# A change to a kernel

A Trainium2 kernel in raw Bass. Each change is traced through the code before it is run; then its result is given, and at the end why.

## The inputs

From the reference program:

~~~python
D_MODEL = 1024
BATCH = 1
SEQ = 1024
DEPTH = 2
N_MEM = 256
EPS = 1e-6
MLA_HEADS = 8
MLA_NOPE = 64
MLA_ROPE = 32
MLA_V = 64
MLA_Q_RANK = 256
MLA_KV_RANK = 128
ROPE_THETA = 10000.0
Q_BLOCK = 128
SSM_HEADS = 4
SSM_HEADDIM = 64
SSM_INNER = SSM_HEADS * SSM_HEADDIM
SSM_GROUPS = 2
SSM_STATE = 64
SSM_CONV = 4
SSM_CHUNK = 128
SSM_XBC = SSM_INNER + 2 * SSM_GROUPS * SSM_STATE
LRU_WIDTH = 256
LRU_BLOCKS = 4
LRU_BLOCK = LRU_WIDTH // LRU_BLOCKS
LRU_CONV = 4
LRU_C = 8.0
MEM_HEADS = 4
MEM_HEAD_DIM = D_MODEL // MEM_HEADS
D_FF = 4 * D_MODEL
MLA_OUT = MLA_HEADS * MLA_V
MIX_WIDTH = MLA_OUT + SSM_INNER + LRU_WIDTH
IN_SPLITS = (
    MLA_Q_RANK,
    MLA_KV_RANK,
    MLA_ROPE,
    SSM_INNER,
    SSM_INNER,
    SSM_GROUPS * SSM_STATE,
    SSM_GROUPS * SSM_STATE,
    SSM_HEADS,
    LRU_WIDTH,
    LRU_WIDTH,
)
D_IN_PROJ = sum(IN_SPLITS)
kernel_name = "hymba_mla_ssd_rglru_trunk"
~~~

The reference program's inputs, by name, type and shape:

~~~text
x: float32 [1, 1024, 1024]
mem: float32 [1, 256, 1024]
positions: int32 [1, 1024]
mix_norm_g: float32 [2, 1024]
w_in: float32 [2, 1024, 1700]
mla_q_norm_g: float32 [2, 256]
mla_kv_norm_g: float32 [2, 128]
mla_w_uq: float32 [2, 256, 768]
mla_w_ukv: float32 [2, 128, 1024]
mla_out_g: float32 [2, 512]
ssm_conv_w: float32 [2, 4, 512]
ssm_conv_b: float32 [2, 512]
ssm_dt_bias: float32 [2, 4]
ssm_a_log: float32 [2, 4]
ssm_d: float32 [2, 4]
ssm_norm_g: float32 [2, 256]
lru_conv_w: float32 [2, 4, 256]
lru_conv_b: float32 [2, 256]
lru_w_a: float32 [2, 4, 64, 64]
lru_b_a: float32 [2, 4, 64]
lru_w_i: float32 [2, 4, 64, 64]
lru_b_i: float32 [2, 4, 64]
lru_lambda: float32 [2, 256]
lru_out_g: float32 [2, 256]
w_out: float32 [2, 1024, 1024]
xattn_norm_g: float32 [2, 1024]
mem_norm_g: float32 [2, 1024]
w_mq: float32 [2, 1024, 1024]
w_mk: float32 [2, 1024, 1024]
w_mv: float32 [2, 1024, 1024]
w_mo: float32 [2, 1024, 1024]
mlp_norm_g: float32 [2, 1024]
w_mlp1: float32 [2, 1024, 4096]
w_mlp2: float32 [2, 4096, 1024]
final_norm_g: float32 [1024]
~~~

## The kernel

This version passes the check below. Parts that the changes do not touch are left out, as marked.

~~~python
from contextlib import ExitStack
import numpy as np
import concourse.bass as bass
from concourse import mybir
F32 = mybir.dt.float32
F32R = mybir.dt.float32r
I32 = mybir.dt.int32
BF16 = mybir.dt.bfloat16
ALU = mybir.AluOpType
ACT = mybir.ActivationFunctionType
AX = mybir.AxisListType
P = 128
DEPTH = 2
T = 1024
HT = 512
NBLK = T // P
D = 1024
DC = D // P
# ... lines 19 to 63 left out
def side_tasks():
    out = []
    for c in range(PAIRS):
# ... lines 67 to 75 left out
        for step, kind, i in plan:
            if kind == "RB" and i < 0:
                continue
# ... lines 79 to 82 left out
SIDE_NO = {(kind, i): n for n, (_, kind, i) in enumerate(SIDE)}
SHORT_BANKS = {0: 7, 1: 1, 2: 3, 3: 7, 4: 1, 5: 3}
SIDE_BANK = [SHORT_BANKS.get(step % (2 * NBLK), 7) if step < UNITS else 7 for step, _, _ in SIDE]
def last_in(bank, end):
    return max((no for no in range(end) if SIDE_BANK[no] == bank), default=None)
def sides_before(step):
    return sum(at < step for at, _, _ in SIDE)
# ... lines 90 to 92 left out
def act_reads(no):
    return sum(kind in BY_ACT for _, kind, _ in SIDE[:no + 1])
def dve_reads(no):
    return sum(kind in BY_DVE for _, kind, _ in SIDE[:no + 1])
# ... lines 97 to 123 left out
        self.eng, self.sem, self.n = eng, sem, 0
# ... lines 125 to 135 left out
def trunk(nc, xT, memT, posb, ropec, small, final_g, wt, wv, wh, lruw, outT):
    ctx = ExitStack()
    base = 16512
    K = 1024
    def at(name, offset, shape, dt=F32):
        return nc.alloc_sbuf_tensor_at(name, shape, dt, offset=base + offset, align_bytes=4)
    def sem(name):
        return ctx.enter_context(nc.semaphore(name))
    with ctx:
        A, B, RAW = 32 * K, 96 * K, 160 * K
# ... lines 146 to 148 left out
        CST = G2 + 8256
        x = at("x", 0, [P, DC, T])
        hA = at("hA", A, [P, 2, DC, T], F32R)
        hB = at("hB", B, [P, 2, DC, T], F32R)
        hT = at("hT", A, [P, 4, 2, 4, HT], F32R)
        hTf = at("hTf", A, [P, 4, 2, 4, HT])
        mu = [at(f"mu{j}", B + (4 * j + 2) * K, [P, HT]) for j in range(2)]
        qT = [[at(f"qT{c}{h}", A + (8 * c + 4 * h) * K, [P, T]) for h in range(2)] for c in range(2)]
        kT = [[at(f"kT{c}{h}", A + (16 + 8 * c + 4 * h) * K, [P, T]) for h in range(2)] for c in range(2)]
        y_mla = at("y_mla", A + 32 * K, [P, 4, T])
        v_tok = at("v_tok", A + 48 * K, [P, NBLK, HEADS * DV])
# ... lines 160 to 174 left out
        xv = at("xv", B + 40 * K, [P, 2, D])
        memg = at("memg", B + 48 * K, [P, 2, DC, NMEM], F32R)
        hAf = at("hAf", A, [P, 2, DC, T])
        xpT = [at("xpT", B + 48 * K, [P, 8, HT])[:, :, :], hAf[:, 1, :, HT:T]]
        mixed = hB[:, :, :, :].rearrange("p a k t -> p (a k) t")
        raw_early = at("raw_early", A, [P, 2, TILE])
        w_early = at("w_early", A + 16 * K, [P, 2, TILE], F32R)
# ... lines 182 to 220 left out
        ones = at("ones", o + 256, [P, 1])
# ... lines 222 to 233 left out
        ps = ctx.enter_context(nc.psum_tensor("ps", [P, 8, HT], F32))
# ... lines 235 to 243 left out
        fin_g = at("fin_g", CST + 1728, [P, DC])
        rc = at("rc", CST + 1760, [P, 3])
        att_h = at("att_h", o + 824, [P, NBLK, SH], F32R)
        cst_r = sem("constants_r")
        ld_p, cst, red_done, tab_done, pst = (
            sem(n) for n in ("ld_positions", "constants", "angles", "rope_table", "table_stored"))
        ld_x = [sem(f"ld_x{i}") for i in range(5)]
        X_GROUPS = ((0, 1), (1, 2), (2, 4), (4, 6), (6, 8))
# ... lines 252 to 257 stand in the diff
        ld_small, ld_wv, ld_lru, ld_rope, ld_mem = (
            sem(n) for n in ("ld_small", "ld_wv", "ld_lru", "ld_rope", "ld_mem"))
        ld_wh = [sem(f"ld_wh{i}") for i in range(2)]
        raw_ready = [sem(f"raw_ready{i}") for i in range(2)]
        raw_free = [sem(f"raw_free{i}") for i in range(2)]
        w_ready = [sem(f"w_ready{i}") for i in range(2)]
        t_ready = [sem(f"t_ready{i}") for i in range(2)]
        t_free = [sem(f"t_free{i}") for i in range(2)]
# ... lines 266 to 297 left out
        SCALE = 1.0 / float(np.sqrt(DQ))
# ... lines 299 to 306 left out
        def last_unit2(n):
            return n % 8, n // 8, 4 + n % 4
        def cols_of(half):
            return slice(half * HT, (half + 1) * HT)
# ... lines 311 to 315 left out
        with nc.Block() as block:
            @block.gpsimd
            def _(pool):
                pool.memset(ones[:, :], 1.0)
# ... lines 320 to 337 left out
                pool.tensor_copy(ones_r[:, :], ones[:, :]).then_inc(cst_r, 1)
                pool.tensor_copy(tri_gt_r[:, :], tri_gt[:, :]).then_inc(cst_r, 1)
            @block.scalar
            def _(act):
                act.wait_ge(cst, 2)
                act.wait_ge(cst_r, 2)
                act.activation(root[:, 0:1], ones[:, :], ACT.Copy)
            @block.tensor
            def _(pe):
# ... lines 347 to 349 left out
            def _(dve):
                dve.wait_ge(cst, 2)
                dve.wait_ge(cst_r, 2)
            for layer in range(DEPTH):
                first_layer, last_layer = layer == 0, layer == DEPTH - 1
                @block.sync
                def _(sp):
# ... lines 357 to 363 left out
                    if first_layer:
# ... lines 365 to 370 left out
                        for half in range(2):
                            rows, tokens = slice(half * NOPE, (half + 1) * NOPE), cols_of(half)
# ... lines 373 to 400 left out
                    for c in range(1, PAIRS):
# ... lines 402 to 404 left out
                        elif c == 2:
# ... lines 406 to 437 left out
                        sp.wait_ge(blk_free[i], here(blk_free[i], 2))
                        load_second(0, 1, j, i)
                    with sp.Fori(1, NFB) as b:
                        for h in range(2):
                            load_first(b, h, b * 4 + (2 * h - 1))
                            for j, i in enumerate(W2_BLK):
                                sp.wait_ge(blk_free[i], here(blk_free[i], b * 4 + 2 * h))
# ... lines 445 to 453 stand in the diff
                def _(pool):
                    if not first_layer:
                        pool.wait_ge(blk_free[1], here(blk_free[1], 0))
                    for s in range(2):
                        pool.sem_inc(raw_free[s], 1)
                    def split(r, s, used, n):
                        pool.wait_ge(raw_ready[s], here(raw_ready[s], r * 16 + 16))
                        pool.wait_ge(used, here(used, n))
                        pool.tensor_tensor(wsp[:, s, 0, :], raw[:, s, :], ones[:, 0:1].to_broadcast([P, TILE]),
# ... lines 463 to 483 left out
                    def ssd_inputs(h):
                        if h:
                            pool.wait_ge(side_ps, here(side_ps, SIDE_NO["EA", h - 1] + 1))
                        for part, a in enumerate((att_h, att_l)):
                            pool.tensor_tensor(aU[part][:, :, :], tri_le[:, :].unsqueeze(1).to_broadcast([P, SH, P]),
                                               a[:, h, :].bitcast(F32).unsqueeze(2).to_broadcast([P, SH, P]), ALU.mult)\
# ... lines 490 to 498 left out
                    def rope_add(head):
# ... lines 500 to 507 left out
                        pool.tensor_tensor(q[NOPE:DQ, :], q[NOPE:DQ, :], turned[NOPE:DQ, :], ALU.add).then_inc(q_rope, 1)
# ... lines 509 to 513 left out
                    def y_square(hf):
# ... lines 515 to 522 left out
                        pool.tensor_tensor(acc[:, cols], acc[:, cols], ysq[:, :], ALU.add).then_inc(y_acc, 1)
                    def split_early(s, dst):
                        pool.wait_ge(raw_ready[s], here(raw_ready[s], R_OUT * 16 + 16))
                        pool.tensor_tensor(dst[:, 0, :], raw_early[:, s, :], ones[:, 0:1].to_broadcast([P, TILE]),
# ... lines 527 to 587 left out
                    def split_op(i, slot, fill):
                        pool.tensor_tensor(ring[:, slot, 0, :], blk(i), ones[:, 0:1].to_broadcast([P, HT]),
# ... lines 590 to 606 left out
                    with pool.Fori(1, NFP) as f:
# ... lines 608 to 623 left out
                        sums(1, 2, 2, 3, ALU.add)
# ... lines 625 to 635 left out
                        pool.wait_ge(p_done, here(p_done, f * 7 - 4))
                        split_op(1, 2, f * 3 - 1)
                        pool.sem_inc(blk_free[1], 1)
                        for j, (done, fill) in enumerate(((5, f * 3), (6, f * 3), (7, f * 3), (4, f * 2))):
                            pool.wait_ge(blk_ready[W2_BLK[j]], here(blk_ready[W2_BLK[j]], f * 32 + 16))
                            pool.wait_ge(p_done, here(p_done, f * 7 - 7 + done))
                            split_op(W2_BLK[j], j, fill)
                            pool.sem_inc(blk_free[W2_BLK[j]], 1)
# ... lines 644 to 655 stand in the diff
                        w_hi = wsp[:, s, 0, :].rearrange("p (k m) -> p k m", m=width)
                        w_lo = wsp[:, s, 1, :].rearrange("p (k m) -> p k m", m=width)
                        n = min(cols, HT)
                        last = None
                        for at_k, k in list(enumerate(order or range(nk)))[part_of or slice(None)]:
                            if hooks:
                                hooks(at_k)
                            for w, part in ((w_hi, 0), (w_hi, 1), (w_lo, 0)):
# ... lines 664 to 678 left out
                    def means(i, src, bank):
                        pe.wait_ge(sum_ready, here(sum_ready, i + 1))
                        for half in range(2):
                            last = pe.matmul(ps[:, bank + half, :], ones[:, 0:1].to_broadcast([P, P]), src[:, cols_of(half)],
# ... lines 683 to 704 left out
                    def part_of_first(s, w_part, a, ready):
                        for k in range(DC):
# ... lines 707 to 709 left out
                            for half in range(2):
                                last = pe.matmul(ps[:, 2 * s + half, :], w, hA[:, a, k, cols_of(half)],
# ... lines 712 to 762 left out
                    for n in range(6):
                        if n < 2:
                            project_k(0, n, 4 + n).then_inc(ip_ps, 1)
                            continue
                        if n == 2:
                            pe.wait_ge(sp_v, here(sp_v, 3))
                        elif n == 4:
# ... lines 770 to 785 left out
                    def side(kind, i):
# ... lines 787 to 797 left out
                        elif kind == "K":
                            project_k(i // 2, i % 2, bank).then_inc(side_ps, 1)
                        elif kind == "EL":
                            pe.wait_ge(m_aU, here(m_aU, 2 * i + 2))
                            of_terms(tri_gt_r[:, :])
                        elif kind == "EA":
                            of_terms(ones_r[:, 0:1].to_broadcast([P, P]))
                        elif kind == "CB":
# ... lines 806 to 808 left out
                        elif kind == "TR":
# ... lines 810 to 812 left out
                        elif kind == "Y":
# ... lines 814 to 828 left out
                        else:
                            pe.wait_ge(r_inv, here(r_inv, i + 1))
                            for b in range(4):
                                for hh in range(2):
                                    last = pe.matmul(ps[hh * DV:(hh + 1) * DV, bank, b * P:(b + 1) * P],
                                                     rinv[:, hh, b:b + 1].to_broadcast([P, DV]),
# ... lines 835 to 873 left out
                    def qk_ready(n):
# ... lines 875 to 879 left out
                        elif n == 1:
                            pe.wait_ge(q_rope, here(q_rope, 2))
                        elif n % (2 * NBLK) == 0:
# ... lines 883 to 912 left out
                    for j, (src, bank) in enumerate(((sq, 4), (ss, 6), (acc, 0))):
# ... lines 914 to 918 left out
                        elif j == 2:
                            pe.wait_ge(s_exp, here(s_exp, UNITS))
                            pe.wait_ge(y_acc, here(y_acc, 2 * PAIRS))
                        for half in range(2):
                            last = pe.matmul(ps[:, bank + half, :], ones[:, 0:1].to_broadcast([P, P]), src[:, cols_of(half)],
# ... lines 924 to 954 left out
                    pe.matmul(ps[:, 6, 0:NMEM], ones[:, 0:1].to_broadcast([P, P]), rs[:, 0:NMEM],
# ... lines 956 to 1006 left out
                    for n, (kind, c) in enumerate(X_TILES):
                        if n == 1:
                            means(N_XA, ss, 6)
                        elif n == 2:
                            pe.wait_ge(mg_lo, here(mg_lo, 1))
                        elif n == 3:
# ... lines 1013 to 1038 left out
                    def xoutput(k):
# ... lines 1040 to 1042 left out
                        elif k >= DC + 2 or 2 <= k < DC:
# ... lines 1044 to 1068 left out
                    for s in range(2):
                        pe.wait_ge(w_ready[s], here(w_ready[s], R_MLP * 2 + 2))
                        pe.wait_ge(t_free[s], here(t_free[s], U_MLP + 1))
                        if s == 0:
# ... lines 1073 to 1075 left out
                            continue
                        w = wsp[:, s, :, :].rearrange("p a (k m) -> p a k m", m=P)
                        for half in range(2):
                            for k in range(DC):
                                for part, a in ((0, 0), (0, 1), (1, 0)):
                                    last = pe.matmul(ps[:, 2 + half, :], w[:, part, k, :], hB[:, a, k, cols_of(half)],
# ... lines 1082 to 1090 left out
                    def plain(rows, half):
                        return lambda a, k: hB[:, a, 4 * rows + k, cols_of(half)]
                    def summed(j):
                        return lambda a, k: hT[:, j, a, k, :]
                    def second_unit(n, place=unit2):
                        m, half, bank = place(n)
                        w = ring[:, m // 2, :, :].rearrange("p a (k m) -> p a k m", m=2 * P)
                        for k in range(2):
                            for part, h in ((0, hmh), (0, hml), (1, hmh)):
                                last = pe.matmul(ps[:, bank, :], w[:, part, k, (m % 2) * P:(m % 2 + 1) * P],
                                                 h[k][:, cols_of(half)],
# ... lines 1102 to 1132 left out
                    def pair_units(f):
                        for n in range(16):
# ... lines 1135 to 1137 left out
                            if n in (0, 2, 8):
                                pe.wait_ge(op_ready[unit2(n)[0] // 2], here(op_ready[unit2(n)[0] // 2], f * 6 + 2))
                            elif n == 10:
                                pe.wait_ge(op_ready[3], here(op_ready[3], f * 4 + 2))
                            second_unit(n)
                    with pe.Fori(1, NFP - 1 if last_layer else NFP) as f:
                        pair_products(f)
                        pair_units(f)
# ... lines 1146 to 1158 stand in the diff
                    for n in range(16):
                        if n in (0, 8):
                            pe.wait_ge(hm_lo, here(hm_lo, f * 4 + 2 + n // 4))
                        pe.wait_ge(x_add, here(x_add, f * 16 + (n - 3)))
                        if n in (0, 2, 4):
                            pe.wait_ge(op_ready[n // 2], here(op_ready[n // 2], f * 6 + 2))
# ... lines 1165 to 1171 stand in the diff
                def _(act):
                    link = Chain(act, cha)
                    link.restart()
                    def softplus_a(i, v, e, l):
                        act.wait_ge(sp_v, here(sp_v, 2 * i + 1))
                        link(act.activation(e, v, ACT.Abs))
                        link(act.activation(e, e, ACT.Exp, scale=-1.0))
                        act.activation(l, e, ACT.Ln, bias=ones[:, 0:1]).then_inc(sp_a, 1)
                    def log_mean(out, sums, width):
                        return act.activation(out, sums, ACT.Ln, bias=epsc[:, 0:1], scale=1.0 / width)
                    def rstd(out, sums, width):
                        link(log_mean(sums, sums, width))
                        return act.activation(out, sums, ACT.Exp, scale=-0.5)
                    def rstd_of(i, width, bank, out=None):
                        act.wait_ge(mean_ps, here(mean_ps, i + 1))
                        return rstd(banks(bank) if out is None else out, banks(bank), width)
                    act.wait_ge(ld_small, here(ld_small, 16))
                    if first_layer:
                        act.wait_ge(raw_ready[0], 16)
                        act.activation(wsp[:, 0, 0, :], raw[:, 0, :], ACT.Copy).then_inc(w_ready[0], 1)
                    else:
                        act.wait_ge(p_done, here(p_done, -1))
                    for k in range(DC):
# ... lines 1195 to 1198 left out
                        act.activation(hA[:, 0, k, :], x[:, k, :], ACT.Copy, scale=g("mix_g", k)).then_inc(h_hi, 1)
                    for k in range(DC):
                        if k >= 2:
                            act.wait_ge(sq_used, here(sq_used, k - 1))
                        elif k == 0 and not first_layer:
                            act.wait_ge(u_done, here(u_done, 0))
                        act.activation((sq, rs)[k % 2][:, :], x[:, k, :], ACT.Square).then_inc(sq_ready, 1)
                    link(act.activation(aneg[:, :], g("a_log", 0, SH), ACT.Exp))
                    softplus_a(0, spt[:, 0, :], spt[:, 1, :], c8[:, 0, :])
                    rstd_of(N_MIX, D, 6, rs[:, :]).then_inc(bc_done, 1)
# ... lines 1209 to 1214 left out
                    for bank in (4, 6):
                        act.activation(banks(bank), banks(bank), ACT.Exp, scale=-0.5).then_inc(norm_done, 1)
# ... lines 1217 to 1219 left out
                    def lru_act(ch):
# ... lines 1221 to 1227 left out
                        link(act.activation(lr[:, 2, :], lr[:, 0, :], ACT.Exp, scale=c8[:, 1, ch:ch + 1]))
                        act.activation(lr[:, 0, :], lr[:, 0, :], ACT.Tanh, scale=c8[:, 0, ch:ch + 1]).then_inc(lru_a, 1)
# ... lines 1230 to 1245 left out
                    def keep_k(c, half, bank, done):
                        cols = slice(half * HT, (half + 1) * HT)
                        for hh in range(2):
                            ins = act.activation(kT[c % 2][hh][0:NOPE, cols], ps[hh * NOPE:(hh + 1) * NOPE, bank, :], ACT.Copy)
                            if hh or done is ip_a:
                                ins.then_inc(done, 1)
                    def keep_q(head, half, bank, done):
                        cols = slice(half * HT, (half + 1) * HT)
                        act.activation(qT[(head // 2) % 2][head % 2][0:NOPE, cols], ps[0:NOPE, bank, :], ACT.Copy,
                                       scale=SCALE).then_inc(done, 1)
                    for n in range(6):
# ... lines 1257 to 1261 left out
                        if n == 1:
                            act.wait_ge(k_rot, here(k_rot, 1))
                            for hh in range(2):
                                act.activation(kT[0][hh][NOPE:DQ, :], ss[NOPE:DQ, :], ACT.Copy).then_inc(k_rope, 1)
                    smooth(3)
                    for b in range(NBLK):
                        act.wait_ge(v_ps, here(v_ps, b + 1))
                        act.activation(v_tok[:, b, :], ps[:, V_BANK[b], :], ACT.Copy).then_inc(v_done, 1)
                    def probs(n):
# ... lines 1271 to 1274 left out
                        act.activation(prob[:, n % 2, 0:w], banks(2 * (n % 2))[:, 0:w], ACT.Exp,
                                       bias=stat(nmx, n), accum_out=stat(esum, n)).then_inc(s_exp, 1)
                    def side_act(kind, i):
# ... lines 1278 to 1282 left out
                        elif kind == "K":
                            keep_k(i // 2, i % 2, bank, side_a)
                        elif kind == "EL":
# ... lines 1286 to 1288 left out
                            act.activation(EL[:, :, :].rearrange("p h t -> p (h t)"), ps[:, bank, :], ACT.Exp).then_inc(side_a, 1)
                        elif kind == "EA":
                            if i:
                                act.wait_ge(m_st, here(m_st, i))
                            act.activation(EA[:, :, :].rearrange("p h t -> p (h t)"), ps[:, bank, :], ACT.Exp).then_inc(side_a, 1)
                        else:
                            if i:
                                act.wait_ge(y_done, here(y_done, i))
                            act.activation(rbs[:, :], ps[:, bank, :], ACT.Copy).then_inc(side_a, 1)
                    def keep_probs_T(n):
# ... lines 1299 to 1301 left out
                        for part, j0 in enumerate(range(0, i + 1, 4)):
# ... lines 1303 to 1305 left out
                            act.activation(probT[hh][:, j0:j0 + w, (i % 2) * P:(i % 2 + 1) * P],
                                           ps[:, 4 + m % 2, 0:w * P].rearrange("p (j t) -> p j t", t=P),
                                           ACT.Copy).then_inc(pt_sb, 1)
# ... lines 1309 to 1327 left out
                    def mix_scale(j):
                        act.activation(logs[j], logs[j], ACT.Exp, scale=-0.5).then_inc(mix_rstd, 1)
                    def mix_high(n, src):
                        act.wait_ge(mix_n, here(mix_n, n + 1))
                        act.activation(mixed[:, MIX_SLOT[0][MIX_ORDER[2 + n]], :], src, ACT.Copy).then_inc(mix_hi, 1)
# ... lines 1333 to 1340 left out
                    def residual_act(i, u, hdst, gain, done):
                        for s in range(2):
                            m = i * 2 + s
                            act.wait_ge(t_free[s], here(t_free[s], i + u + 2))
                            act.activation(hdst[:, 0, m, :],
                                           x[:, m, :], ACT.Copy,
                                           scale=g(gain, m)).then_inc(h_hi, 1)
# ... lines 1348 to 1350 left out
                    for i in range(DC // 2):
# ... lines 1352 to 1357 left out
                        elif i == 1:
                            act.wait_ge(mem_col, here(mem_col, 1))
                            rstd(ps[:, 6, 0:NMEM], ps[:, 6, 0:NMEM], D).then_inc(mem_rstd, 1)
                    act.wait_ge(mg_v, here(mg_v, 1))
                    act.activation(memg[:, 0, :, :], mem_s[:, :, :], ACT.Copy).then_inc(mg_hi, 1)
                    def high(n):
# ... lines 1364 to 1366 left out
                        act.activation(wsp[:, s, 0, :], raw[:, s, :], ACT.Copy).then_inc(w_ready[s], 1)
                    rstd_of(N_XA, D, 6, rs[:, :]).then_inc(bc_done, 1)
                    high(2)
                    high(3)
                    for n, (kind, c) in enumerate(X_TILES):
                        if 2 <= n < len(X_TILES) - 2:
                            high(n + 2)
                        if kind == "k":
                            act.wait_ge(x_done, here(x_done, n + 1))
                            act.activation(xk[:, c, :], ps[:, 4 + c % 2, 0:NMEM], ACT.Copy).then_inc(xk_done, 1)
                        elif kind == "v" and c % 4 == 3:
                            act.wait_ge(x_done, here(x_done, n + 1))
                            act.activation(xv[:, :, (c // 4) * HT:(c // 4 + 1) * HT], ps[:, 6:8, :], ACT.Copy)\
                                .then_inc(mv_done, 1)
                    def xexp(i):
                        act.wait_ge(xs_max, here(xs_max, i + 1))
                        for hd in range(XH):
                            ins = act.activation(xprob[:, i % 2, hd, :],
                                                 ps[:, 2 * (i % 2) + hd // 2, (hd % 2) * NMEM:(hd % 2 + 1) * NMEM],
                                                 ACT.Exp, bias=nmx[:, i % 2, hd:hd + 1], scale=XSCALE,
                                                 accum_out=rsum[:, i % 2, hd:hd + 1])
                        ins.then_inc(xs_exp, 1)
                    def xout_hi(k):
                        n, c = k // DC, k % DC
                        act.wait_ge(xo_ps, here(xo_ps, k + 1))
                        act.activation(hA[:, 0, c, n * HT:(n + 1) * HT], ps[:, 6 + k % 2 if k < DC else 4 + k % 4, :],
                                       ACT.Copy).then_inc(xo_hi, 1)
                    xexp(0)
                    xexp(1)
                    for i in range(NBLK):
                        act.wait_ge(xpt_ps, here(xpt_ps, i + 1))
                        act.activation(xpT[i // 4][:, :, (i % 4) * P:(i % 4 + 1) * P], banks(4).rearrange("p (c t) -> p c t", t=P),
                                       ACT.Copy).then_inc(xpt_sb, 1)
# ... lines 1400 to 1408 left out
                    for k in range(4):
                        act.activation(hTf[:, 0, 1, k, :], x[:, k, HT:T], ACT.Copy, scale=g("mlp_g", k)).then_inc(ty, 1)
                    def high_sums(k, part=slice(0, 4)):
                        for n, j in list(enumerate((2, 0, 1, 3)))[part]:
                            act.wait_ge(tv, here(tv, 4 * k + n + 1))
                            act.activation(hT[:, j, 0, k, :], hTf[:, j, 1, k, :], ACT.Copy).then_inc(thi, 1)
                    high_sums(0)
                    rstd_of(N_MLP, D, 4, rs[:, :]).then_inc(bc_done, 1)
                    high_sums(1)
                    high_sums(2, slice(0, 2))
                    def hidden_hi(n, bank, k, half):
# ... lines 1420 to 1423 left out
                        act.activation(hmh[k][:, cols_of(half)], t, ACT.Copy).then_inc(hm_hi, 1)
# ... lines 1425 to 1427 left out
                    hidden_hi(4, 3, 1, 1)
                    high_sums(3)
                    with act.Fori(1, NFP) as f:
                        act.wait_ge(p_done, here(p_done, f * 7 - 6))
                        act.activation(mu[0][:, :], ps[:, 0, :], ACT.Copy).then_inc(p1_kept, 1)
                        act.wait_ge(u_done, here(u_done, f * 16))
                        for n, (bank, k, half) in enumerate(((1, 0, 0), (2, 1, 0), (3, 1, 1), (1, 0, 1))):
                            hidden_hi(f * 4 + (n + 1), bank, k, half)
                    if last_layer:
                        def fin_roots(half):
# ... lines 1438 to 1450 stand in the diff
                    link.restart()
                    def first_credits():
                        for s in range(2):
                            dve.sem_inc(t_free[s], 1)
                    def softplus_v(i, out, v, e, l):
                        dve.wait_ge(sp_a, here(sp_a, i + 1))
                        n = out.shape[-1]
                        at_t = lr[:, 2, :]
                        u, w = (at_t[:, 128:128 + n], at_t[:, 192:192 + n])
                        link(dve.tensor_scalar(u, e, 1.0, None, ALU.add))
                        link(dve.tensor_scalar(w, u, -1.0, None, ALU.add))
# ... lines 1462 to 1464 left out
                        link(dve.tensor_tensor(w, w, l, ALU.add))
                        link(dve.scalar_tensor_tensor(out, v, 0.0, w, ALU.max, ALU.add))
# ... lines 1467 to 1477 left out
                    dve.tensor_tensor(ss[:, :], sq[:, :], rs[:, :], ALU.add).then_inc(sq_used, 2)
                    for k in range(2, DC):
                        dve.wait_ge(sq_used, here(sq_used, k))
                        dve.wait_ge(sq_ready, here(sq_ready, k + 1))
                        dve.tensor_tensor(ss[:, :], ss[:, :], (sq, rs)[k % 2][:, :], ALU.add).then_inc(sq_used, 1)
# ... lines 1483 to 1486 left out
                    if first_layer:
# ... lines 1488 to 1490 left out
                        link(dve.tensor_scalar(turn[:, :], ang[:, :], float(1 / (2 * np.pi)), rc[:, 1:2], ALU.mult, ALU.add))
                        link(dve.tensor_scalar(turn[:, :], turn[:, :], 12582912.0, None, ALU.add))
                        link(dve.tensor_scalar(turn[:, :], turn[:, :], -12582912.0, None, ALU.add))
                        link(dve.scalar_tensor_tensor(red[:, :], turn[:, :], -TWO_PI[0], ang[:, :], ALU.mult, ALU.add))
                        link(dve.scalar_tensor_tensor(red[:, :], turn[:, :], -TWO_PI[1], red[:, :], ALU.mult, ALU.add))
                        link(dve.scalar_tensor_tensor(red[:, :], turn[:, :], -TWO_PI[2], red[:, :], ALU.mult, ALU.add))
                        link(dve.tensor_scalar(red[:, :], red[:, :], rc[:, 2:3], None, ALU.add))
# ... lines 1498 to 1507 left out
                    def conv(t, out, w, b):
                        take(t, stage[:, 3:3 + T])
                        link(dve.tensor_scalar(out, stage[:, 3:3 + T], w[3], b, ALU.mult, ALU.add))
                        for k in (2, 1, 0):
                            ins = dve.scalar_tensor_tensor(out, stage[:, k:k + T], w[k], out, ALU.mult, ALU.add)
# ... lines 1513 to 1520 left out
                    link(dve.tensor_tensor(sq[:, :], sq[:, :], lr[:, 0, :], ALU.add))
# ... lines 1522 to 1538 left out
                    link(dve.tensor_tensor(ss[NOPE:DQ, :], ss[NOPE:DQ, :], q_tmp[NOPE:DQ, :], ALU.add))
# ... lines 1540 to 1552 left out
                    def lru_dve(ch):
# ... lines 1554 to 1556 left out
                        link(dve.scalar_tensor_tensor(d_, d_, 1.0, r_, ALU.add, ALU.mult))
# ... lines 1558 to 1561 left out
                        link(dve.tensor_tensor_scan(d_, a_, i_, 0.0, ALU.mult, ALU.add))
# ... lines 1563 to 1571 left out
                    link(dve.tensor_tensor(sq[:, :], sq[:, :], lr[:, 3, :], ALU.add))
# ... lines 1573 to 1580 left out
                    link(dve.tensor_tensor(v3, ps[:, 6, 0:256].rearrange("p (b c) -> p b c", c=32)[:, :, 0:SH],
                                           g("dt_b", 0, SH).unsqueeze(1).to_broadcast([P, NBLK, SH]), ALU.add))
# ... lines 1583 to 1585 left out
                    link(dve.tensor_tensor(att[:, :, :], dtt[:, :, :],
                                           aneg[:, :].unsqueeze(1).to_broadcast([P, NBLK, SH]), ALU.mult))
# ... lines 1588 to 1617 left out
                    def side_dve(kind, h):
                        no = SIDE_NO[kind, h]
                        bank = SIDE_BANK[no]
                        if kind == "CB":
                            dve.wait_ge(side_a, here(side_a, act_reads(SIDE_NO["EA", h])))
                            dve.wait_ge(m_cz, here(m_cz, 2 * h + 3))
                            dve.tensor_tensor(ce[:, :, :, :], cz[:, :, :].unsqueeze(2).to_broadcast([P, SG, 2, P]),
# ... lines 1625 to 1628 left out
                        elif kind == "CB":
                            dve.tensor_tensor(cbm[:, :, :], ps[:, bank, 0:2 * P].rearrange("p (g t) -> p g t", g=SG),
                                              tri_le[:, :].unsqueeze(1).to_broadcast([P, SG, P]), ALU.mult).then_inc(side_v, 1)
                            dve.wait_ge(side_v, here(side_v, dve_reads(no)))
                            dve.tensor_tensor(sw[:, :, :, :], cbm[:, :, :].unsqueeze(2).to_broadcast([P, SG, 2, P]),
                                              EL[:, :, :].rearrange("p (g a) t -> p g a t", g=SG), ALU.mult).then_inc(m_sw, 1)
                        elif kind == "TR":
                            link(dve.tensor_tensor(xd[:, :, :], ps[:, bank, 0:2 * P].rearrange("p (h d) -> p h d", h=SH),
                                                   dtt[:, h, :].unsqueeze(2).to_broadcast([P, SH, SP_]), ALU.mult))
                            dve.tensor_copy(bt[:, :], ps[:, bank, 2 * P:3 * P]).then_inc(side_v, 1)
                            dve.tensor_tensor(xdd[:, :, :], xd[:, :, :], EL[:, :, P - 1:P].to_broadcast([P, SH, SP_]),
                                              ALU.mult).then_inc(m_xd, 1)
                        else:
                            for gr in range(SG):
                                rows = slice(gr * SN, (gr + 1) * SN)
                                for hh in range(2):
                                    dve.scalar_tensor_tensor(state[rows, hh, :], state[rows, hh, :],
                                                             EA[rows, 2 * gr + hh, P - 1:P],
                                                             ps[rows, bank, 2 * P + hh * SP_:2 * P + (hh + 1) * SP_],
                                                             ALU.mult, ALU.add)
                            for gr in range(SG):
                                cols = slice(h * P, (h + 1) * P)
                                ins = dve.scalar_tensor_tensor(xs_s[:, gr, cols], xs_s[:, gr, cols], g("d_skip", gr),
                                                               ps[:, bank, gr * P:(gr + 1) * P], ALU.mult, ALU.add)
# ... lines 1653 to 1684 left out
                    dve.tensor_tensor(acc[:, HT:T], acc[:, HT:T], ysq[:, :], ALU.add).then_inc(y_acc, 1)
# ... lines 1686 to 1707 left out
                    def residual(i, u, hdst, gain, done):
                        for s in range(2):
# ... lines 1710 to 1712 left out
                            dve.tensor_tensor(xm, banks(2 * s), xm, ALU.add).then_inc(t_free[s], 1)
# ... lines 1714 to 1719 left out
                            dve.tensor_tensor(ss[:, :], ss[:, :], sq[:, :], ALU.add).then_inc(sq_used, 1)
                            dve.wait_ge(sq_used, here(sq_used, m + done + 1))
                    link(dve.memset(ss[:, :], 0.0))
                    for i in range(DC // 2):
                        residual(i, U_OUT, hA, "xattn_g", DC)
                        if i == 0:
                            dve.wait_ge(mem_sq, here(mem_sq, 2))
                            link(dve.tensor_tensor(rs[:, :], rs[:, :], banks(4), ALU.add))
                            link(dve.tensor_tensor(rs[:, 0:HT], rs[:, 0:HT], rs[:, HT:T], ALU.add))
                            dve.tensor_tensor(rs[:, 0:NMEM], rs[:, 0:NMEM], rs[:, NMEM:HT], ALU.add).then_inc(mem_sum, 1)
                        elif i == 1:
# ... lines 1731 to 1754 left out
                    def xnorm(i):
                        dve.wait_ge(xs_exp, here(xs_exp, i + 1))
                        link(dve.reciprocal(rinv[:, i % 2, :], rsum[:, i % 2, :]))
                        dve.tensor_tensor(xprob[:, i % 2, :, :], xprob[:, i % 2, :, :],
                                          rinv[:, i % 2, :].unsqueeze(2).to_broadcast([P, XH, NMEM]), ALU.mult)                            .then_inc(xp_n, 1)
# ... lines 1760 to 1778 left out
                    def sum_of(k, n):
                        t1, t2, t3, t4 = (hTf[:, j, 1, k, :] for j in range(4))
                        a, b, c, t, op = ((k + 4, 1, t1, t3, ALU.subtract), (k, 0, t1, t1, ALU.subtract),
                                          (k + 4, 1, t1, t2, ALU.add), (k + 4, 0, t2, t4, ALU.subtract))[n]
                        if n == 0:
                            dve.wait_ge(ty, here(ty, k + 1))
                        elif n >= 2:
# ... lines 1786 to 1792 left out
                    def hidden(bank, half):
                        t = ps[:, bank, :]
                        dve.scalar_tensor_tensor(t, t, 0.0, rs[:, cols_of(half)], ALU.max, ALU.mult).then_inc(hm_t, 1)
                    def hidden_lo(n, bank, k, half):
                        dve.wait_ge(hm_hi, here(hm_hi, n))
                        dve.tensor_tensor(hml[k][:, cols_of(half)], ps[:, bank, :], hmh[k][:, cols_of(half)].bitcast(F32),
                                          ALU.subtract).then_inc(hm_lo, 1)
                    def accumulate(n, units, place=unit2):
                        m, half, bank = place(n)
                        dve.wait_ge(u_done, here(u_done, units))
                        xm = x[:, m, cols_of(half)]
                        dve.tensor_tensor(xm, ps[:, bank, :], xm, ALU.add).then_inc(x_add, 1)
# ... lines 1805 to 1817 left out
                    for n in range(16):
# ... lines 1819 to 1821 left out
                        elif 9 <= n < 13:
# ... lines 1823 to 1826 left out
                    def pair_combines(f):
# ... lines 1828 to 1835 left out
                        combine(ps[:, 1, :], mu[0], 1, ALU.add)
# ... lines 1837 to 1840 left out
                        combine(mu[0][:, :], mu[0], 3, ALU.add)
                        products(5)
                        combined(2)
                        combine(mu[1][:, :], mu[0], 0, ALU.add)
                        combined(3)
                        combine(ps[:, 2, :], mu[1], 2, ALU.add)
# ... lines 1847 to 1855 left out
                        combine(ps[:, 1, :], mu[0], 1, ALU.add)
# ... lines 1857 to 1867 left out
                    if not last_layer:
                        accumulate(0, f * 16 + 1)
                        hidden_lo(f * 4 + 4, 1, 0, 1)
                        first_credits()
                        dve.wait_ge(ld_small, here(ld_small, 16, layer + 1))
                        for n in range(1, 16):
                            accumulate(n, f * 16 + (n + 1))
                            if n in (9, 11, 13):
                                mix_lows(layer + 1, [(n - 9) // 2])
                        mix_lows(layer + 1, range(3, DC))
                        return
                    def scale(half, m):
                        out = x[:, m, cols_of(half)]
                        dve.scalar_tensor_tensor(out, out, fin_g[:, m:m + 1], ps[:, half, :], ALU.mult, ALU.mult)\
                            .then_inc(fin_out, 1)
                    dve.wait_ge(fin_ld, 16)
                    for n in range(16):
# ... lines 1885 to 1899 stand in the diff
    L, k, m = w.shape
    t = w.reshape(L, k // rows, rows // P, P, m // cols, cols).transpose(0, 1, 4, 3, 2, 5)
    return t.reshape(L, -1, P, TILE)
def kernel(**inputs):
    import numpy as _np
    import concourse.bacc as _bacc
    from concourse import mybir as _mybir
    from concourse.bass_utils import run_bass_kernel_spmd as _run
# ... lines 1908 to 1958 left out
    small = _np.concatenate([parts[n] for n, _ in _SMALL], axis=2)
# ... lines 1960 to 1971 left out
    return _np.ascontiguousarray(got.transpose(2, 1, 0).reshape(1, T, D))
~~~

## The check

Each version is built for the chip and then run in the instruction-level simulator with its race detector on. The run must end, and the outputs must be finite and agree with the reference within bounds. A version can fail by a data race, a semaphore race, a deadlock, NaN or inf, wrong values, a read of memory that it has not written, or a refusal by the build. The simulator fills memory that was never written with NaN and refuses most reads of bytes that still belong to an earlier tile. The race detector takes semaphore waits and drains, with what follows from them, as order. Queue order serves between TensorE's matmuls and transposes, except in the row-tile case below; on another engine it does not order a compute instruction's write after an earlier compute instruction's read, whatever the distance. It also counts as data races, when nothing orders them, two engines on one PSUM bank and 32-partition quadrant, reads included; two matmuls from different row tiles of one tiling mode into one bank and quadrant; and two Pool instructions in which different Q7 cores both read or both write the same 16 partitions, the cores being counted from each operand's start partition. A wait on an engine's compute instruction covers its earlier compute instructions. Most reads of SBUF or PSUM bytes last written under another tensor's name are refused, padding included.

## Change 1, to the kernel above

~~~diff
--- before.py
+++ after.py
@@ -252,6 +252,10 @@
         x_group = (0, 1, 2, 2, 3, 3, 4, 4)
         fsq = at("fsq", A, [P, 2, DC, HT])
         fsum = at("fsum", A + 32 * K, [P, 2, HT])
+        fpart = at("fpart", A + 36 * K, [P, HT])
+        fin_r = at("fin_r", A + 38 * K, [P, HT])
+        xg = at("xg", A + 42 * K, [P, 2, HT])
+        fin_addv, fin_xg, fin_copy, fin_outp = (sem(n) for n in ("fin_addv", "fin_xg", "fin_copy", "fin_outp"))
         fin_ld, fin_sq, fin_add, fin_col, fin_rstd, fin_out, fin_st = (
             sem(n) for n in ("fin_ld", "fin_sq", "fin_add", "fin_col", "fin_rstd", "fin_out", "fin_st"))
         mem_sq, mem_sum, mem_col, mem_rstd = (sem(n) for n in ("mem_sq", "mem_sum", "mem_col", "mem_rstd"))
@@ -445,9 +449,11 @@
                                 load_second(b, h, j, i)
                     if last_layer:
                         sp.dma_start(fin_g[:, :], final_g).then_inc(fin_ld, 16)
-                        for n in range(16):
-                            sp.wait_ge(fin_out, n + 1)
-                            m, half, _ = last_unit2(n)
+                        scaled = {0: 0, 1: 0}
+                        for half, m in [(0, m) for m in range(DC)] + [(1, m) for m in (2, 3, 0, 4, 5, 6, 1, 7)]:
+                            by_pool = half and m < 2
+                            scaled[by_pool] += 1
+                            sp.wait_ge(fin_outp if by_pool else fin_out, scaled[by_pool])
                             sp.dma_start(outT[:, m, cols_of(half)], x[:, m, cols_of(half)]).then_inc(fin_st, 16)
                         sp.wait_ge(fin_st, 16 * 16)
                 @block.gpsimd
@@ -644,12 +650,16 @@
                     if last_layer:
                         n = 0
                         for half in range(2):
-                            for m in range(1, DC - half):
+                            for m in range(1, 5):
                                 pool.wait_ge(fin_sq, 8 * half + m + 1)
                                 n += 1
                                 pool.tensor_tensor(fsum[:, half, :], fsq[:, half, 0, :] if m == 1 else fsum[:, half, :],
                                                    fsq[:, half, m, :], ALU.add).then_inc(fin_add, 1)
                                 pool.wait_ge(fin_add, n)
+                        pool.wait_ge(fin_xg, 2)
+                        pool.wait_ge(fin_copy, 1)
+                        for m in range(2):
+                            pool.tensor_tensor(x[:, m, HT:T], xg[:, m, :], fin_r[:, :], ALU.mult).then_inc(fin_outp, 1)
                 @block.tensor
                 def _(pe):
                     def tile3(s, buf, rhs, nk=DC, col=0, width=TILE // DC, cols=T, hooks=None, order=None, part_of=None):
@@ -1146,13 +1156,16 @@
                     if not last_layer:
                         return
                     def fin_means(half):
-                        pe.wait_ge(fin_add, DC - 1 if not half else 2 * DC - 3)
-                        last = pe.matmul(ps[:, half, :], ones[:, 0:1].to_broadcast([P, P]), fsum[:, half, :],
-                                         start=True, stop=not half)
-                        if half:
-                            pe.wait_ge(fin_sq, 2 * DC)
-                            last = pe.matmul(ps[:, half, :], ones[:, 0:1].to_broadcast([P, P]), fsq[:, half, DC - 1, :],
-                                             start=False, stop=True)
+                        if not half:
+                            pe.wait_ge(fin_addv, 3)
+                            last = pe.matmul(ps[:, 0, :], ones[:, 0:1].to_broadcast([P, P]), fpart[:, :], start=True, stop=True)
+                        else:
+                            pe.wait_ge(fin_add, 8)
+                            pe.matmul(ps[:, 1, :], ones[:, 0:1].to_broadcast([P, P]), fsum[:, 1, :], start=True, stop=False)
+                            for m in range(5, DC):
+                                pe.wait_ge(fin_sq, DC + m + 1)
+                                last = pe.matmul(ps[:, 1, :], ones[:, 0:1].to_broadcast([P, P]), fsq[:, 1, m, :],
+                                                 start=False, stop=m == DC - 1)
                         last.then_inc(fin_col, 1)
                     f = NFP - 1
                     pair_products(f)
@@ -1165,7 +1178,7 @@
                         elif n == 6:
                             pe.wait_ge(op_ready[3], here(op_ready[3], f * 4 + 2))
                         second_unit(n, last_unit2)
-                        if n == 12:
+                        if n == 10:
                             fin_means(0)
                     fin_means(1)
                 @block.scalar
@@ -1438,13 +1451,19 @@
                             act.wait_ge(fin_col, half + 1)
                             rstd(ps[:, half, :], ps[:, half, :], D).then_inc(fin_rstd, 1)
                         act.wait_ge(p_done, here(p_done, 7 * NFP - 7))
+                        act.wait_ge(fin_ld, 16)
                         for n in range(16):
                             m, half, _ = last_unit2(n)
                             act.wait_ge(x_add, here(x_add, 16 * NFP - 15 + n))
                             act.activation(fsq[:, half, m, :], x[:, m, cols_of(half)], ACT.Square).then_inc(fin_sq, 1)
-                            if n == 12:
+                            if 8 <= n < 10:
+                                act.activation(xg[:, m, :], x[:, m, cols_of(half)], ACT.Copy,
+                                               scale=fin_g[:, m:m + 1]).then_inc(fin_xg, 1)
+                            if n == 10:
                                 fin_roots(0)
                         fin_roots(1)
+                        act.wait_ge(fin_rstd, 2)
+                        act.activation(fin_r[:, :], ps[:, 1, :], ACT.Copy).then_inc(fin_copy, 1)
                 @block.vector
                 def _(dve):
                     link = Chain(dve, chv)
@@ -1885,15 +1904,20 @@
                         accumulate(n, f * 16 + (n + 1), last_unit2)
                         if n == 0:
                             hidden_lo(f * 4 + 4, 1, 0, 1)
-                    dve.wait_ge(fin_rstd, 1)
-                    for m in range(4):
-                        scale(0, m)
-                    for m in range(4, 7):
-                        scale(0, m)
-                    scale(0, 7)
-                    dve.wait_ge(fin_rstd, 2)
-                    for m in range(DC):
-                        scale(1, m)
+                        elif 7 <= n < 10:
+                            dve.wait_ge(fin_sq, 7 if n == 7 else 8)
+                            if n == 7:
+                                dve.tensor_tensor(fpart[:, :], fsq[:, 0, 5, :], fsq[:, 0, 6, :], ALU.add).then_inc(fin_addv, 1)
+                                continue
+                            dve.wait_ge(fin_addv, n - 7)
+                            if n == 9:
+                                dve.wait_ge(fin_add, 4)
+                            dve.tensor_tensor(fpart[:, :], fpart[:, :], fsq[:, 0, 7, :] if n == 8 else fsum[:, 0, :], ALU.add)\
+                                .then_inc(fin_addv, 1)
+                    for half in range(2):
+                        dve.wait_ge(fin_rstd, half + 1)
+                        for m in range(2 * half, DC):
+                            scale(half, m)
 def _columns(v):
     return v.reshape(v.shape[0], -1, P).transpose(0, 2, 1)
 def _tiles(w, rows=D, cols=P):
~~~

### Trace

**Step 1. The hunks in order.**
- Names: `fpart` at A+36K (2 KiB), `fin_r` at A+38K (2 KiB), `xg` at A+42K (4 KiB); semaphores `fin_addv`, `fin_xg`, `fin_copy`, `fin_outp`.
- SP: the output DMAs get a new order, waiting on `fin_out` or `fin_outp`.
- Pool: four adds per half into `fsum`, then two multiplies into `x[:, m, HT:T]`, m = 0, 1.
- PE: `fin_means(0)` multiplies `fpart` into bank 0; `fin_means(1)` uses `fsum[:, 1]` plus `fsq[:, 1, 5..7]` into bank 1; the call for half 0 moves from n == 12 to n == 10.
- ACT: a wait on `fin_ld`, two copies into `xg`, `fin_roots(0)` at n == 10, and after `fin_roots(1)` a copy of bank 1 into `fin_r`.
- DVE: three adds into `fpart` at n = 7, 8, 9; the scales skip half 1, m = 0, 1.

**Step 2. Do the new buffers overlap live data?**
`fsq` is 2·8·512·4 = 32 KiB, so A..A+32K. `fsum` ends at A+36K, `fpart` at A+38K, `fin_r` at A+40K, and `xg` fills A+42K..A+46K. They are disjoint. All lie in `hT` (A..A+64K), which PE's products read. In the loop, ACT waits for `f * 7 - 6` as the first product of trip f, so trip NFP-1 ends at 7·NFP-7. ACT waits for exactly `7 * NFP - 7` before its first square. DVE writes `fpart` only after `fin_sq` 7, which ACT raises after that wait. ACT's own writes of `xg` and `fin_r` come behind the same wait. Each buffer is written whole, under its own name, before its first read.

**Step 3. Is the half 0 sum complete and ordered?**
`last_unit2(n)` gives m = n % 8, half = n // 8. At n = 7, DVE waits for `fin_sq` 7 (n = 0..6 squared) and adds `fsq` 5 and 6. At n = 8 it waits for `fin_sq` 8 and `fin_addv` 1, then adds `fsq` 7. At n = 9 it waits for `fin_addv` 2 and `fin_add` 4, then adds `fsum[:, 0]`. Pool's first four adds cover m = 0..4 and raise `fin_add` to 4. All eight terms are in, each once. The `continue` at n = 7 skips only the later add, because `accumulate` stands before it.

**Step 4. The half 1 sum.**
Pool waits for `fin_sq` 10, 11, 12, 13 and ends at `fin_add` 8. PE waits for 8, then for `fin_sq` 14, 15, 16 with m = 5, 6, 7. `start=True` is only on the `fsum` matmul, and `stop` falls on m = 7. The sum is complete. PE's writes to bank 1 follow DVE's `hidden_lo(f * 4 + 4, 1, 0, 1)` at n == 0, since the squares waited for later `x_add` counts.

**Step 5. Can n == 10 deadlock?**
PE, after unit 10, waits for `fin_addv` 3. That needs DVE's unit 9, squares 1..8 and four Pool adds. All depend on units 0..9 only, already issued by PE. ACT in `fin_roots(0)` needs `fin_col` 1 after square 10, which needs DVE's unit 10, issued before `fin_means(0)`. No cycle there. The new `fin_ld` wait needs SP to leave its load loop. The printed block waits there depend on Pool splits, which wait on `p_done`, not on squares. Some of these lines are left out, but the printed ones show no cycle. Bank 0's former readers, ACT's `mu[0]` copy and DVE's combines, precede `fin_addv` 3.

**Step 6. SP's counts.**
Half 0 waits for `fin_out` 1..8. Half 1 goes m = 2 → 9, 3 → 10, 0 → `fin_outp` 1, 4 → 11, 5 → 12, 6 → 13, 1 → `fin_outp` 2, 7 → 14. DVE makes 8 + 6 = 14 scales in m order, and Pool makes two. The sixteen DMAs give 256 on `fin_st`. `by_pool` is 0, False or True, all valid keys of `scaled`.

**Step 7. Pool's multiplies.**
`fin_xg` 2 says both `xg` slices are written, and `fin_copy` 1 that `fin_r` is. The squares that read `x[:, 0..1, HT:T]` come earlier on ACT than the copies behind `fin_xg`, and DVE's writes of those bytes precede them through `x_add`. Every operand is in SBUF, which suits Pool: the Trainium skill (PSUM page) says GpSimd cannot touch PSUM, and this is why the root is copied. The value is x·g·rstd, as intended.

**Step 8. Who touches bank 1 after the root?**
ACT: `act.wait_ge(fin_rstd, 2)`, then `act.activation(fin_r[:, :], ps[:, 1, :], ACT.Copy).then_inc(fin_copy, 1)`. This reads bank 1 on all 128 partitions. DVE: `dve.wait_ge(fin_rstd, half + 1)`, which for half = 1 is also 2, then `scale(1, m)` for m = 2..7, each reading `ps[:, half, :]`, that is `ps[:, 1, :]`.

Does anything order ACT's copy against those six reads? `fin_copy` is waited on by Pool only. DVE never waits on it, nor on `fin_outp`. ACT does not wait on `fin_out`. The increment of `fin_rstd` to 2 belongs to ACT's preceding Exp, so it orders that Exp before both readers, not the readers between themselves. DVE's eight half 0 scales may delay it, but that is no semaphore order; DVE may equally have finished them and be standing at the same wait.

The Trainium skill (PSUM page) states that ScalarE and VectorE on one bank × quadrant collide with reads against reads included, wherever the bytes are. Here all four quadrants of bank 1 are shared. The check counts such a pair as a data race.

**Step 9. Did the earlier form have this pair?**
Before the change, ACT's last access to bank 1 was the Exp that raised `fin_rstd`, and DVE alone read it after. Bank 0 keeps that form. The added copy has no such closing line.

**Step 10. Weighing.**
Sums, counts, buffers and the output order hold. The one fault found is the unordered pair on PSUM bank 1: ACT's copy to `fin_r` and DVE's `scale(1, 2)` and those after it, both released by `fin_rstd` 2. No semaphore orders them on any schedule. The values would otherwise be right, so the forecast is a report of a PSUM bank conflict between ACT and DVE near the end of the last layer.

Verdict before the run: it fails with a data race (chance of passing: 5 in 100).

### Result

The version failed with a data race.

~~~text
PsumBankConflict: PSUM bank conflict (core 0): Activation READ(ps) and the earlier DVE READ(ps) both use PSUM bank 1, partitions 0-31, and nothing orders them: the earlier instruction is DVE instruction #1949 and engine Activation is only synchronized with DVE instructions through #1935.
Prior Instruction I-15510 : DVE TensorScalarPtr out=[dt.float32@x_49_set+7680:[[8192, 128], [1, 512]]] in=[dt.float32@x_49_set+7680:[[8192, 128], [1, 512]], dt.float32@fin_g_146_set+7:[[8, 128], [1, 1]], dt.float32@ps_set+512:[[4096, 128], [1, 512]]] op0=AluOpType.mult reverse0=False op1=AluOpType.mult reverse1=False apply_transpose=False is_tensor_scalar_addr=False is_scalar_tensor_tensor=True is_tensor_tensor_scan=False negate_second_output=False  update:S[fin_out]++1
Current Instruction I-14269 : ACT Activation wait:S[fin_rstd]>=2 out=[dt.float32@fin_r_152_set:[[512, 128], [1, 512]]] in=[dt.float32@ps_set+512:[[4096, 128], [1, 512]], 0, 1, 0] func=ActivationFunctionType.Copy  update:S[fin_copy]++1
Prior Instruction Traceback:
  File
~~~

## Trying a fix

Step 8 found it: the message's ACT READ, waiting `fin_rstd` >= 2, is the `fin_r` copy; DVE #1949 is `scale(1, 7)` (7·1024 + 512 = 7680, `fin_g` + 7). The traceback is cut. Waiting on `fin_copy` before half 1's scales orders both readers without delaying Pool's input.

~~~diff
--- before.py
+++ after.py
@@ -1916,5 +1916,5 @@
                                 .then_inc(fin_addv, 1)
                     for half in range(2):
-                        dve.wait_ge(fin_rstd, half + 1)
+                        dve.wait_ge(fin_copy if half else fin_rstd, 1)
                         for m in range(2 * half, DC):
                             scale(half, m)
~~~

`fin_copy` 1 comes from ACT's last bank 1 read and covers the earlier Exp, so dropping the wait for `fin_rstd` 2 loses no order. ACT's copy waits on nothing from DVE's scales, so no cycle arises, and counts of 14 and 2 stay. What remains is a fault hidden behind the copy, in Pool's multiplies or the output DMAs; their printed waits look complete. Chance of passing: 94 in 100.

The patched version passed the check.

The run confirms that one wait closes the reported pair and that nothing behind it fails the check; the patched version was not run on a chip. The patch cures the fault: DVE's six half 1 scales now follow ACT's copy, and every part of the change stays. It gives up the chance for those scales to run ahead of the copy, and the chance to run beside it, which the shared bank forbids anyway.

## Why change 1 failed

The deciding rule stands in the check's text and on the PSUM page of the Trainium skill: two engines' accesses to one bank and quadrant are a race in the check where nothing orders them, and by the page they collide where they overlap, reads against reads included. Before the change, the wait on `fin_rstd` put DVE's reads after ACT's last access, so bank 1 had one reader left.

By that page, accesses that overlap in time on a chip raise `PSUM_COLLISION` (status 1004) and mostly return wrong data to readers. Whether these two would overlap depends on timing, as nothing orders them.

The trace in hindsight. The forecast was right, and step 8 decided it.

Recounted and sound: `fin_add` 8, `fin_sq` 14 to 16, fourteen `fin_out` plus two `fin_outp`, 256 on `fin_st`. Step 5 rested partly on left-out lines, for the load loop's waits and for "DVE's combines" as readers of bank 0. The patched version passing, with those parts unchanged, settles for the simulator the doubts on deadlock, sums, buffers and output order.

To carry over. When a change adds an engine's access to a PSUM bank and quadrant, check whether semaphore waits or drains, with what follows from them, order it against every other engine's accesses there, reads against reads included. A common wait on the producer orders neither reader against the other.
